# A change to a kernel

A Trainium2 kernel in raw Bass. Each change is traced through the code before it is run; then its result is given, and at the end why.

## The inputs

From the reference program:

~~~python
D_MODEL = 1024
BATCH = 1
SEQ = 1024
DEPTH = 2
DEC_BATCH = 8
DEC_SEQ = 1
PAST_LEN = 256
PAGE_SIZE = 128
N_MIXERS = 2
N_A_LAYERS = (DEPTH + 1) // 2
N_B_LAYERS = DEPTH // 2
WINDOWS = (128, 512, 2048)
DILATIONS = (1, 4, 16)
N_GROUPS = 3
A_HEADS = 8
A_HEAD_DIM = 64
A_BLOCK = 128
R_HEADS = 4
R_QK_DIM = D_MODEL // R_HEADS
R_V_DIM = 2 * R_QK_DIM
R_CHUNK = 128
FFN_HIDDEN = ((8 * D_MODEL + 3 * 256 - 1) // (3 * 256)) * 256
ROPE_THETA = 10000.0
EPS = 1e-6
kernel_name = "dilated_window_retention_hybrid_step"
_drawn_inputs = setup_inputs
def setup_inputs(seed: int = 0) -> dict:
    key = jax.random.key(seed)
    ks = jax.random.split(key, 24)
    f32 = jnp.float32
    def nrm(k, shape, scale):
        return scale * jax.random.normal(k, shape, f32)
    a_width = A_HEADS * A_HEAD_DIM
    r_in = R_HEADS * (2 * R_QK_DIM + 2 * R_V_DIM)
    return {
        "x_prompt": nrm(ks[0], (BATCH, SEQ, D_MODEL), 1.0),
        "x_sample": nrm(ks[1], (DEC_BATCH, DEC_SEQ, D_MODEL), 1.0),
        "cache_kv_g0": nrm(ks[2], (N_A_LAYERS, DEC_BATCH, min(WINDOWS[0], PAST_LEN), 2, A_HEADS, A_HEAD_DIM), 1.0),
        "cache_kv_g1": nrm(ks[3], (N_A_LAYERS, DEC_BATCH, min(WINDOWS[1], PAST_LEN), 2, A_HEADS, A_HEAD_DIM), 1.0),
        "cache_kv_g2": nrm(ks[4], (N_A_LAYERS, DEC_BATCH, min(WINDOWS[2], PAST_LEN), 2, A_HEADS, A_HEAD_DIM), 1.0),
        "state_retention": nrm(ks[5], (N_B_LAYERS, DEC_BATCH, R_HEADS, R_QK_DIM, R_V_DIM), 1.0),
        "mix_norm": 1.0 + nrm(ks[6], (DEPTH, D_MODEL), 0.1),
        "ffn_norm": 1.0 + nrm(ks[7], (DEPTH, D_MODEL), 0.1),
        "a_w_qkv": nrm(ks[8], (N_A_LAYERS, D_MODEL, N_GROUPS * 3 * a_width), D_MODEL ** -0.5),
        "a_q_norm": 1.0 + nrm(ks[9], (N_A_LAYERS, N_GROUPS, A_HEAD_DIM), 0.1),
        "a_k_norm": 1.0 + nrm(ks[10], (N_A_LAYERS, N_GROUPS, A_HEAD_DIM), 0.1),
        "a_w_o": nrm(ks[11], (N_A_LAYERS, a_width, D_MODEL), a_width ** -0.5),
        "r_w_in": nrm(ks[12], (N_B_LAYERS, D_MODEL, r_in), D_MODEL ** -0.5),
        "r_out_norm": 1.0 + nrm(ks[13], (N_B_LAYERS, R_HEADS, R_V_DIM), 0.1),
        "r_w_o": nrm(ks[14], (N_B_LAYERS, R_HEADS * R_V_DIM, D_MODEL), (R_HEADS * R_V_DIM) ** -0.5),
        "f_w_gate": nrm(ks[15], (DEPTH, D_MODEL, FFN_HIDDEN), D_MODEL ** -0.5),
        "f_w_up": nrm(ks[16], (DEPTH, D_MODEL, FFN_HIDDEN), D_MODEL ** -0.5),
        "f_w_down": nrm(ks[17], (DEPTH, FFN_HIDDEN, D_MODEL), FFN_HIDDEN ** -0.5),
    }
def setup_inputs(seed=0):
    import zlib
    import numpy as np
    out = dict(_drawn_inputs(seed))
    spreads = {}
    factors = {'a_q_norm': 2.956}
    for name, (base, spread) in spreads.items():
        noise = np.random.default_rng([zlib.crc32(name.encode()), seed]).standard_normal(out[name].shape)
        drawn = base * np.exp(spread * noise) if base else spread * noise
        out[name] = __import__('jax').numpy.asarray(drawn.astype(out[name].dtype))
    for name, factor in factors.items():
        out[name] = (out[name] * factor).astype(out[name].dtype)
    return out
~~~

## The kernel

This version passes the check below. Parts that the changes do not touch are left out, as marked.

~~~python
from contextlib import ExitStack
import concourse.bass as bass
from concourse import mybir
F32 = mybir.dt.float32
F32R = mybir.dt.float32r
ALU = mybir.AluOpType
ACT = mybir.ActivationFunctionType
AX = mybir.AxisListType
P = 128
D = 1024
KC = D // P
NS, NP = 8, 1024
T = NS + NP
TG = 3
TS = T // TG
MT = 1 + NP // P
UW = 2048
HC = UW // KC
G, H, DH = 3, 8, 64
AW = H * DH
# ... lines 21 to 25 left out
SLOTS = 3
CS = 3
RS = 4
QKV_J, WO_J, FFN_J, R1_J, RO_J = 6 * MT, 8 * TG, 12 + 8 * TG, 12 + 2 * MT + 12, 8 * TG
J_QKV = 0
J_WO = J_QKV + G * QKV_J
J_FFN0 = J_WO + WO_J
J_R1 = J_FFN0 + FG * FFN_J
J_RO = J_R1 + RH * R1_J
J_FFN1 = J_RO + RH * RO_J
U_QKV = 0
U_WO = U_QKV + 6 * G
U_FFN0 = U_WO + 3
U_R1 = U_FFN0 + 3 * FG
U_RO = U_R1 + 6 * RH
U_FFN1 = U_RO + 3 * RH
UNITS = U_FFN1 + 3 * FG
AU = G * NP // P
M_ORDER = (1, 2, 0, 3, 4, 5, 6, 7, 8)
PAIRS = 3 * G
TILES = PAIRS * MT
QB, RW = 3, 3
AT_PIECES = [2 if a // 8 == 2 else 1 for a in range(AU)]
AT_PREV = [1 <= a < 8 or 8 <= a < 16 and a % 2 == 1 for a in range(AU)]
QS = 4
HEAD_ORDER = (2, 4, 3, 5, 0, 6, 1, 7)
TURN_ORDER = (1, 2, 0, 3)
EXP_ORDER = (2, 3, 4, 5, 0, 1, 6, 7)
T_ORDER = (1, 2, 0)
C_ORDER = (2, 3, 4, 5, 6, 7, 0, 1)
OUT_TILES = [(0, 1, 2), (3, 4, 5), (6, 7)]
def free(j, i=0, per=0):
# ... lines 58 to 63 stand in the diff
    return 2 * MT * (n // MT) + 6 * (n % MT // 3) + n % 3 + 4
def tile_stores(n):
    return 4 if M_ORDER[n % MT] == 0 else 1
def stores_to(n, b):
    return sum(tile_stores(x) for x in range(b, n, QB))
def r_stores_to(n, b):
    return sum(4 if x == 6 + M_ORDER.index(0) else 1 for x in range(b, n, RW))
def r_stored(h, n):
    b = n % RW
    return h * (16 * r_stores_to(27, b)) + 16 * (r_stores_to(n, b) + 1)
def tile_columns(m):
    return 0 if m == 0 else NS + P * (m - 1)
def trunk(nc, x, w, c, kv_cache, state_in, y, kv_p, kv_s, ret_p, ret_s, scratch):
    qkv_dram, acc_dram, q_dram, k_dram, v_dram, g_dram = scratch
    ctx = ExitStack()
    def sb(name, shape, dt=F32, scope=None):
        return (scope or ctx).enter_context(nc.sbuf_tensor(name, shape, dt))
    def sem(name):
        return ctx.enter_context(nc.semaphore(name))
    xT = sb("xT", [P, KC, T])
    raw = sb("raw", [P, SLOTS, UW])
    wH = sb("wH", [P, SLOTS, UW], F32R)
    wL = sb("wL", [P, SLOTS, UW], F32R)
    gains = sb("gains", [P, 4, KC])
    small = sb("small", [P, 2])
# ... lines 89 to 91 left out
    ident = sb("ident", [P, P])
    tokn = sb("tokn", [P, 4, MT])
    ron = sb("ron", [P, RH, 4])
    top = ExitStack()
    oH = sb("oH", [P, 4, T], F32R, top)
    oL = sb("oL", [P, 4, T], F32R, top)
    top.close()
    top = ExitStack()
    yH = sb("yH", [P, 4, T], F32R, top)
    yL = sb("yL", [P, 4, T], F32R, top)
    top.close()
    top = ExitStack()
    ropeC = sb("ropeC", [P, MT, DH], scope=top)
    ropeS = sb("ropeS", [P, MT, DH], scope=top)
    qkg = sb("qkg", [P, 2 * G, DH], scope=top)
    junk = sb("junk", [P, AW], scope=top)
# ... lines 108 to 113 left out
    ot = sb("ot", [P, QB, AW], scope=top)
# ... lines 115 to 117 left out
    cosR = sb("cosR", [P, T], scope=top)
    sinR = sb("sinR", [P, T], scope=top)
    B = ExitStack()
    hidH = sb("hidH", [P, 2, T], F32R, B)
    hidL = sb("hidL", [P, 2, T], F32R, B)
    B.close()
    B = ExitStack()
    rw = sb("rw", [P, RW, 2 * TS], scope=B)
    un = sb("un", [P, 4, TS], scope=B)
    xs2 = sb("xs2", [P, KC, NS], scope=B)
    B.close()
    top.close()
    top = ExitStack()
    sb("top", [P, 2 * T], scope=top)
    sb("top_hidden", [P, 4 * T], scope=top)
    gt = sb("gt", [P, 3, TS], scope=top)
    ur = sb("ur", [P, 3, TS], scope=top)
    A = ExitStack()
    hH = sb("hH", [P, KC, T], F32R, A)
    hL = sb("hL", [P, KC, T], F32R, A)
    B = ExitStack()
    xs0 = sb("xs0", [P, KC, NS], scope=B)
    B.close()
    sq = sb("sq", [P, 4, TS], scope=A)
    acc = sb("acc", [P, T], scope=A)
    rt = sb("rt", [P, TG, TS], scope=A)
    A.close()
    A = ExitStack()
    bS = sb("bS", [P, 2, NS, H], scope=A)
    bl = sb("bl", [NS * H, 4], scope=A)
    B = ExitStack()
# ... lines 149 to 162 stand in the diff
    cw = sb("cw", [P, 2, G, H], scope=B2)
    cm = sb("cm", [P, 4, H], scope=B2)
    cp = sb("cp", [P, AW], scope=B2)
    bV = sb("bV", [P, NS, 2, AW], scope=B2)
    B2.close()
    B.close()
    B = ExitStack()
    bP = sb("bP", [NS * H, 2 * P], scope=B)
    bM = sb("bM", [P, NS, NS * H], scope=B)
    bT = sb("bT", [P, 2, NS, NS * H], scope=B)
    bD = sb("bD", [P, AW // 2], scope=B)
    bE = sb("bE", [P, 2, NS], scope=B)
    bA = sb("bA", [P, AW // 2], scope=B)
    B.close()
    A.close()
    A = ExitStack()
    kd = sb("kd", [P, 2, 2, P], scope=A)
    qd = sb("qd", [P, 2, 2, P], scope=A)
    sT = sb("sT", [P, 2, P], scope=A)
    state = sb("state", [P, 2, RV], scope=A)
    rsq = sb("rsq", [P, 4, P], scope=A)
    rr = sb("rr", [P, 2, P], scope=A)
    ry = sb("ry", [P, 2, 4, P], scope=A)
    zS = sb("zS", [P, RS, 2, RV], scope=A)
    zV = sb("zV", [P, RS, RV], scope=A)
# ... lines 188 to 209 left out
    ps = ctx.enter_context(nc.psum_tensor("ps", [P, 8, 512], F32))
# ... lines 211 to 218 left out
    table_loaded = sem("table_loaded")
# ... lines 220 to 225 left out
    stored = [sem(f"stored{b}") for b in range(QB)]
# ... lines 227 to 232 left out
    aqk_loaded = [sem(f"aqk_loaded{b}") for b in range(QS)]
    av_loaded = [sem(f"av_loaded{b}") for b in range(QS)]
# ... lines 235 to 275 left out
    def tok(t):
        return slice(t * TS, (t + 1) * TS)
# ... lines 278 to 281 left out
    with nc.Block() as block:
        @block.gpsimd
        def _(pool):
            for s in range(SLOTS):
                if s == 2:
                    pool.wait_ge(x_loaded[TG - 1], 16)
                if s == 0:
                    pool.dma_start(raw[:, 0, 0:2 * AW], w[0, :, 0:2 * AW]).then_inc(w_first, 16)
                    pool.dma_start(raw[:, 0, 2 * AW:UW], w[0, :, 2 * AW:UW]).then_inc(raw_loaded[0], 16)
# ... lines 291 to 308 left out
            for u in range(3, U_WO + SLOTS):
                pp, part = (u - SLOTS) // 2, (u - SLOTS) % 2
                pool.wait_ge(lo_ready[u % SLOTS], u // SLOTS)
                pool.wait_ge(job_done, 2 * MT * pp + tile_done(M_ORDER.index(0)) - 3 * (1 - part))
# ... lines 313 to 340 left out
                load(h, 0, first)
                load(h, 1, first)
                for ch in range(8):
                    pool.wait_ge(rsq_ready, h * 8 + (ch + 1))
                    pool.tensor_tensor(rsq[:, 0:2, :], rsq[:, 0:2, :], rsq[:, 2:4, :], ALU.add).then_inc(rsq_half, 1)
                    pool.wait_ge(rsq_half, h * 8 + (ch + 1))
                    pool.tensor_tensor(rsq[:, 0, :], rsq[:, 0, :], rsq[:, 1, :], ALU.add).then_inc(rsq_added, 1)
                load(h, 2, first)
            square_sums(3)
            with pool.Fori(first + RH, UNITS // SLOTS) as r:
                for s in range(SLOTS):
                    load(r, s)
        @block.sync
        def _(sp):
            sp.dma_start(gains[:, :, :], c["gains"]).then_inc(x_loaded[0], 16)
            sp.dma_start(xT[:, 0:4, tok(0)], x[:, 0:4, tok(0)]).then_inc(x_loaded[0], 16)
            sp.dma_start(xT[:, 4:KC, tok(0)], x[:, 4:KC, tok(0)]).then_inc(x_second, 16)
            sp.dma_start(xT[:, :, tok(1)], x[:, :, tok(1)]).then_inc(x_loaded[1], 16)
            for dst, src in ((small[:, :], c["small"]), (ident[:, :], c["ident"]),
                             (ropeC[:, :, :], c["ropeC"]), (ropeS[:, :, :], c["ropeS"]), (qkg[:, :, :], c["qkg"])):
                sp.dma_start(dst, src).then_inc(const_loaded, 16)
            sp.dma_start(xT[:, :, tok(2)], x[:, :, tok(2)]).then_inc(x_loaded[2], 16)
            for r, m in enumerate(M_ORDER):
                if r >= 3:
                    sp.wait_ge(row_sum, r - 2)
# ... lines 366 to 374 stand in the diff
                else:
                    sp.wait_ge(drained[n % NB], n // NB + 2)
                dst = qkv_dram[pp // 3, pp % 3, :, :]
                if m == 0:
                    for j in range(4):
                        sp.dma_start(dst[0:NS, j * P:(j + 1) * P], ot[32 * j:32 * j + NS, b, 0:P]).then_inc(stored[b], 16)
                else:
# ... lines 382 to 401 stand in the diff
                        (slice(0, 64), 1, kv_cache[1][b, :, cols].rearrange("(l r) n -> l r n", r=4)[:, 0, :]),
                        (slice(64, 80), 1, kv_cache[2][b, :, cols].rearrange("(l r) n -> l r n", r=16)[:, 0, :]),
                        (slice(80, 83), 1, qkv_dram[:, 1 + s, b, :]))
            def sample_load(b):
                if b >= 2:
                    sp.wait_ge(b_scored, b - 1)
                for part, tl, src in cache_rows(b, 0):
                    sp.dma_start(bK[part, b % 2, tl, :], src).then_inc(b_loaded[b % 2], 16)
                for part, tl, g in ((slice(0, P), 0, 0), (slice(0, 64), 1, 1), (slice(64, 80), 1, 2)):
# ... lines 411 to 419 stand in the diff
                sp.wait_ge(stored[b], 16 * (stores_to(TILES, b) + 1))
            sample_load(0)
            sample_load(1)
            for a in range(AU):
                sp.wait_ge(acc_ready, a + 1)
                for part, dst in pieces(acc_dram[a // 8], a):
                    sp.dma_start(dst, al[part, a % 2, :, :].rearrange("p h n -> p (h n)")).then_inc(acc_stored[a % 2], 16)
                if 1 <= a and a + QS - 1 < AU:
                    at_load(a + QS - 1, (2,), av_loaded)
                if a + QS < AU:
                    at_load(a + QS, (0, 1), aqk_loaded)
                if 2 <= a + 1 < NS:
                    sample_load(a + 1)
                if a == NS + 2:
                    sp.wait_ge(b_scored, NS)
                    sp.dma_start(bM[:, :, :], c["blockmask"]).then_inc(table_loaded, 16)
                    sp.dma_start(bD[:, :], c["diagmask"]).then_inc(table_loaded, 16)
                    sp.dma_start(bE[:, :, :], c["select"]).then_inc(table_loaded, 16)
            for k in range(2):
                sp.wait_ge(acc_stored[k], 16 + 16 * sum(AT_PIECES[k::2]))
            def cb_load(m):
                rows = slice(C_ORDER[m] * P, (C_ORDER[m] + 1) * P)
                sp.dma_start(cb[:, m % CS, :, :, :].rearrange("p g h n -> p g (h n)"),
                             acc_dram[:, rows, :].rearrange("g p n -> p g n")).then_inc(cb_loaded[m % CS], 16)
            def bv_load(b):
                for part, tl, src in cache_rows(b, 1):
                    sp.dma_start(bV[part, b, tl, :], src).then_inc(bv_loaded[b // 2], 16)
# ... lines 447 to 456 left out
            for g in range(G):
                sp.dma_start(kv_s[g][:, 0:kv_s[g].shape[1] - 1, :], kv_cache[g][:, 1:, :]).then_inc(copied, 16)
            for g in range(G):
                n = kv_p[g].shape[0]
                for s in range(2):
                    sp.dma_start(kv_p[g][:, s, :], qkv_dram[g, 1 + s, T - n:T, :]).then_inc(copied, 16)
                    sp.dma_start(kv_s[g][:, kv_s[g].shape[1] - 1, s * AW:(s + 1) * AW], qkv_dram[g, 1 + s, 0:NS, :]).then_inc(copied, 16)
            sp.wait_ge(job_done, J_FFN0)
            sp.dma_start(cosR[:, :], c["cosR"]).then_inc(table_loaded, 16)
            sp.dma_start(sinR[:, :], c["sinR"]).then_inc(table_loaded, 16)
            sp.dma_start(ron[:, :, :], c["ron"]).then_inc(table_loaded, 16)
            def r1_stores(h):
# ... lines 469 to 476 left out
                for v, m in enumerate(M_ORDER):
                    sp.wait_ge(v_ready, h * MT + (v + 1))
# ... lines 479 to 496 left out
            def chunk_load(h, ch):
                k, c_ = ch % RS, chunk_slot(ch)
                head = bass.ds(h, 1)
                cols = slice(NS + ch * P, NS + (ch + 1) * P)
# ... lines 501 to 527 left out
            def chunk_loads(h, first=False):
# ... lines 529 to 531 left out
                if first:
                    sp.dma_start(eye[:, :, :, :], c["eye"]).then_inc(table_loaded, 16)
                    sp.dma_start(gsel[:, :], c["gsel"]).then_inc(table_loaded, 16)
# ... lines 535 to 573 left out
            sp.wait_ge(copied, 16 * (G + 4 * G + TG - 1 + KC))
# ... lines 575 to 578 left out
        def _(act):
# ... lines 580 to 605 left out
            for k in range(KC):
# ... lines 607 to 612 left out
                if k < 4:
                    hi = act.activation(wH[:, 0, k * AW:(k + 1) * AW], raw[:, 0, k * AW:(k + 1) * AW], ACT.Copy)
# ... lines 615 to 624 left out
            for n in range(TILES):
                pp, m, b = n // MT, M_ORDER[n % MT], n % NB
                if n % MT == 0:
                    cut_hi(2 * pp + 2, 2 * MT * pp)
                if n % MT == 6:
                    cut_hi(2 * pp + 3, 2 * MT * pp + 15)
                if n < MT and n + 3 < MT:
# ... lines 632 to 634 left out
                if pp % 3 < 2:
# ... lines 636 to 643 left out
                    if n < MT:
# ... lines 645 to 650 left out
                else:
                    if n == 2 * MT:
                        act.wait_ge(tok_ready, 1)
                    act.wait_ge(stored[n % QB], 16 * (stores_to(n, n % QB) + 1))
                    act.activation(ot[:, n % QB, 0:heads * DH], ps[:, b, 0:heads * DH], ACT.Copy, scale=tokn[:, 2, m:m + 1]).then_inc(drained[b], 1)
                if n == MT - 1:
                    act.activation(tokn[:, 3, :], tokn[:, 0, :], ACT.Sqrt, scale=1.0 / EPS).then_inc(tok_root, 1)
            for b in range(QB):
                act.wait_ge(stored[b], 16 * (stores_to(TILES, b) + 1))
            for b in range(NB):
                act.sem_inc(drained[b], G * QKV_J // NB - len(range(b, TILES, NB)))
            def queries(f):
                act.wait_ge(q_turned, f + 1)
                if f:
                    act.wait_ge(s_done, 2 * f)
                act.activation(aq[:, :, :], ps[:, 0, :].rearrange("p (c t) -> p c t", c=4), ACT.Copy).then_inc(aq_ready, 1)
            def exps(f, xs):
                for x in xs:
                    w_ = sc[:, f % 2, x, (0 if AT_PREV[f] else P):2 * P]
                    act.activation(w_, w_, ACT.Exp, bias=al[:, f % 2, x, DH:DH + 1],
                                   accum_out=al[:, f % 2, x, DH + 1:DH + 2]).then_inc(p_ready, 1)
            def turned_odd(a, n):
                q = TURN_ORDER[n]
                act.wait_ge(p_turned, 4 * a + n + 1)
                src = ps[:, 7, :].rearrange("p (x h t) -> p x h t", x=2, h=2)
                if AT_PREV[a]:
# ... lines 677 to 683 stand in the diff
            queries(0)
            queries(1)
            exps_half(0, 0)
            exps_half(0, 1)
            for a in range(AU):
                turned_odd(a, 1)
                turned_odd(a, 3)
                if a + 2 < AU:
                    queries(a + 2)
                if a + 1 < AU:
                    exps_half(a + 1, 0)
                    exps_half(a + 1, 1)
            act.wait_ge(b_step, 2)
            act.activation(bP[:, 0:211], bP[:, 0:211], ACT.Exp, bias=bl[:, 0:1], accum_out=bl[:, 1:2]).then_inc(b_exp, 1)
            cut_hi(U_WO + 2, J_WO)
            def tile_exp(m):
                act.wait_ge(c_max, 3 * m + 3)
                act.activation(cw[:, m % 2, :, :], cw[:, m % 2, :, :], ACT.Exp).then_inc(cw_exp, 1)
            tile_exp(0)
            for m in range(NP // P):
                act.wait_ge(c_step, 4 * m + 4)
                for hh in range(H):
                    part = cb[:, m % CS, 2, hh, 0:DH]
                    mult = act.activation(part, part, ACT.Copy, scale=cw[:, m % 2, 2, hh:hh + 1])
                mult.then_inc(cw_exp, 1)
                if m + 1 < NP // P:
                    tile_exp(m + 1)
                if m:
                    act.wait_ge(co_turned, m)
                    cols = slice(NS + C_ORDER[m - 1] * P, NS + (C_ORDER[m - 1] + 1) * P)
                    act.activation(oH[:, :, cols], ps[:, 6, :].rearrange("p (c t) -> p c t", c=4), ACT.Copy).then_inc(o_hi, 1)
            act.wait_ge(co_turned, NP // P)
            cols = slice(NS + C_ORDER[-1] * P, NS + (C_ORDER[-1] + 1) * P)
# ... lines 717 to 746 left out
            def r1_head(h, first):
                def unit_cut(u):
                    cut_hi(U_R1 + u + 2, J_R1 + (0, 6, 12, 12 + 15, 12 + 2 * MT, 18 + 2 * MT)[u], h, 6, R1_J)
# ... lines 750 to 754 left out
                if first:
                    act.wait_ge(ms_done, 1)
                    act.activation(tokn[:, 3, :], ps[:, 6, 0:2 * MT].rearrange("p (m a) -> p m a", a=2)[:, :, 0], ACT.Sqrt, bias=epsb,
# ... lines 758 to 771 left out
                for u in range(2):
                    unit_cut(4 + u)
                    for q in range(6):
                        jj = 12 + 2 * MT + u * 6 + q
                        act.wait_ge(drained[jj % NB], drain(J_R1 + jj, h, R1_J))
                        act.activation(rw[:, n % RW, 0:TS], rw[:, n % RW, 0:TS], ACT.Silu).then_inc(silu_done, 1)
                        if first and u == 0 and q == 0:
                            act.wait_ge(table_loaded, 16 * 8)
# ... lines 780 to 844 left out
        def _(pe):
# ... lines 846 to 850 left out
            def token_sums():
                for m in range(MT):
                    c0 = tile_columns(m)
                    for p0, p1 in [(0, P)] if m else [(32 * j, 32 * j + 32) for j in range(4)]:
                        mm = pe.matmul(ps[p0:p1, 6, 2 * m:2 * m + 2], acc[:, c0:c0 + p1 - p0], ones[:, 0:2], start=True, stop=True)
                mm.then_inc(ms_done, 1)
# ... lines 857 to 859 left out
            def passes(out, lhs, rhs, base=None):
                n = len(lhs)
                for k in range(n):
                    if base is not None:
                        pe.wait_ge(h_lo, base + k + 1)
                    for q, (a, b) in enumerate(((0, 0), (0, 1), (1, 0))):
                        mm = pe.matmul(out, lhs[k][a], rhs[k][b], start=(k == 0 and q == 0), stop=(k == n - 1 and q == 2))
                return mm
# ... lines 868 to 870 left out
            def tile_part(s, part, m, b, xs, base=None):
                c0 = tile_columns(m)
                if m == 0:
                    for kc in range(part * 4, part * 4 + 4):
                        for j in range(4):
                            mm = pe.matmul(ps[32 * j:32 * j + NS, b, 0:P], xs[:, kc, :], raw[:, s, kc % 4 * AW + j * P:kc % 4 * AW + (j + 1) * P],
                                           start=(kc == 0), stop=(kc == KC - 1))
                    return mm
                for kc in range(part * 4, part * 4 + 4):
                    if base is not None:
                        pe.wait_ge(h_lo, base + kc + 1)
                    if base == 0 and part:
                        pe.wait_ge(dve_first, kc - 2)
                    for q, (x_, w_) in enumerate(((hH, wH), (hH, wL), (hL, wH))):
                        mm = pe.matmul(ps[:, b, :], x_[:, kc, c0:c0 + P], w_[:, s, kc % 4 * AW:(kc % 4 + 1) * AW],
                                       start=(kc == 0 and q == 0), stop=(kc == KC - 1 and q == 2))
                return mm
# ... lines 888 to 901 left out
                            passes(ps[:, b, 0:TS], wv, [[x_[:, k, tok(t)] for x_ in (oh, ol)] for k in range(4)])\
                                .then_inc(job_done, 1)
                            j += 1
                            if n and j - j0 == 2 * KC + 4:
                                sums(n, 0)
                if n:
                    sums(n, 1)
            pe.wait_ge(dve_first, 1)
            for _ in range(24):
                pe.matmul(ps[:, 7, 0:P], ones[:, :], ones[:, :], start=True, stop=True)
            for pp in range(PAIRS):
                for a in range(3):
                    for part in range(2):
                        if a == 0 and pp:
                            unit_ready(2 * pp + part)
                        for n in range(MT * pp + 3 * a, MT * pp + 3 * a + 3):
                            m, b = M_ORDER[n % MT], n % NB
                            if part == 0:
                                if pp == 0 and n > 3:
                                    pe.wait_ge(h_lo, ((tile_columns(m) + P - 1) // TS + 1) * KC)
                                pe.wait_ge(drained[b], n // NB + 1)
                            tile_part((2 * pp + part) % SLOTS, part, m, b, xs0, {0: 0, 3: KC}.get(n)).then_inc(job_done, 1)
            def turn(f):
                k = f % QS
                pe.wait_ge(aqk_loaded[k], 32 * sum(AT_PIECES[k:f + 1:QS]))
# ... lines 927 to 938 stand in the diff
                pe.wait_ge(ak_ready, f + 1)
                if f:
                    pe.wait_ge(s_masked, 4 * f)
                for n, x in enumerate(HEAD_ORDER):
                    rows = slice(x // 4 * DH, (x // 4 + 1) * DH)
                    if n == 4 and f >= 2:
                        pe.wait_ge(acc_ready, f - 1)
                    for hf in ((0, 1) if AT_PREV[f] else (1,)):
                        mm = pe.matmul(ps[:, 2 + x // 2, (x % 2) * 256 + hf * P:(x % 2) * 256 + (hf + 1) * P],
                                       aq[rows, x % 4, :], ak[rows, (f + 1 + hf) % 2, x % 4, :], start=True, stop=True)
                    if n in (3, 7):
                        mm.then_inc(s_done, 1)
            def turn_p(a, n):
                q = TURN_ORDER[n]
                pe.wait_ge(p_ready, 8 * a + 2 * n + 2)
                if a or n >= 2:
                    pe.wait_ge((pt_ready, pt_ready2)[n % 2], 2 * a + n // 2)
                for x in (2 * q, 2 * q + 1):
                    for hf in ((0, 1) if AT_PREV[a] else (1,)):
                        mm = pe.transpose(ps[:, 6 + n % 2, (x % 2) * 256 + hf * P:(x % 2) * 256 + (hf + 1) * P],
                                          sc[:, a % 2, x, hf * P:(hf + 1) * P], ident[:, :])
                mm.then_inc(p_turned, 1)
            def values(a):
                k = a % QS
                halves = (0, 1) if AT_PREV[a] else (1,)
                pe.wait_ge(av_loaded[k], 16 * sum(AT_PIECES[k:a + 1:QS]))
                if a + 1 < AU:
                    pe.wait_ge(s_masked, 4 * (a + 1) + 3)
                for n, q in enumerate(TURN_ORDER):
                    pe.wait_ge((pt_ready, pt_ready2)[n % 2], 2 * a + n // 2 + 1)
                    for x in (2 * q, 2 * q + 1):
# ... lines 970 to 976 stand in the diff
                pe.wait_ge(drained[b], drain(J_WO - NB + b))
            turn(0)
            scores(0)
            turn(1)
            for a in range(AU):
                if a + 1 < AU:
                    scores(a + 1)
                for n in range(4):
                    turn_p(a, n)
                if a + 2 < AU:
                    turn(a + 2)
                values(a)
            pe.wait_ge(b_scored, NS)
            pe.wait_ge(acc_ready, AU)
            pe.transpose(ps[0:64, 3, 0:P], bS[:, 0, :, :].rearrange("p b h -> p (b h)"), ident[:, :])
            pe.transpose(ps[0:64, 3, P:P + 83], bS[0:83, 1, :, :].rearrange("p b h -> p (b h)"), ident[0:83, 0:83]).then_inc(b_turned, 1)
            pe.wait_ge(b_step, 4)
            pe.transpose(ps[:, 4, 0:64], bP[:, 0:P], ident[0:64, 0:64])
            pe.transpose(ps[0:83, 4, 64:128], bP[:, P:P + 83], ident[0:64, 0:64]).then_inc(b_pturned, 1)
            def combined(m):
                pe.wait_ge(co_ready, m + 1)
                if m:
                    pe.wait_ge(o_lo, m)
                for p in range(4):
                    mm = pe.transpose(ps[:, 6, p * P:(p + 1) * P], cp[:, p * P:(p + 1) * P], ident[:, :])
                mm.then_inc(co_turned, 1)
# ... lines 1003 to 1005 left out
                for rows, tl in ((slice(0, P), 0), (slice(0, 83), 1)):
                    for half in range(2):
                        mm = pe.matmul(ps[64 * half:64 * half + 64, 7, 0:AW // 2], bT[rows, tl, m, :], bV[rows, m, tl, half * (AW // 2):(half + 1) * (AW // 2)],
                                       start=(m == 0 and tl == 0), stop=(m == NS - 1 and tl == 1))
                if m == NS - 1:
                    mm.then_inc(b_pv, 1)
            def mixed(n):
# ... lines 1013 to 1018 left out
                if n == 14:
                    pe.wait_ge(b_diag, 1)
                    for p in range(4):
                        mm = pe.matmul(ps[:, 7, p * NS:(p + 1) * NS], bA[:, p % 2 * P:(p % 2 + 1) * P], bE[:, p // 2, :], start=True, stop=True)
                    mm.then_inc(b_out, 1)
# ... lines 1024 to 1058 left out
            def r1_head(h, first):
                jj = 0
                for u in (0, 1, 2, 4, 5):
                    s = unit_ready(U_R1 + u, h, 6)
                    if u == 2:
                        for a in range(3):
                            for part in range(2):
                                if a == 0 and part == 1:
                                    unit_ready(U_R1 + 3, h, 6)
                                for v in range(3 * a, 3 * a + 3):
                                    if part == 0 and v < NB:
                                        bank_free(J_R1 + 12 + v, h, R1_J)
                                    if part == 0 and v >= NB:
                                        pe.wait_ge(v_ready, h * MT + (v - NB + 1))
                                    tile_part((U_R1 + 2 + part) % SLOTS, part, M_ORDER[v], v % NB, xs2).then_inc(job_done, 1)
                        jj += 2 * MT
                    else:
                        if u == 4:
                            pe.wait_ge(v_ready, h * MT + (MT - 2))
                        for x, t in enumerate(T_ORDER):
                            for f in range(2):
# ... lines 1080 to 1084 left out
                                if u == 4 and x == 0:
                                    pe.wait_ge(v_ready, h * MT + (MT - 1 + f))
# ... lines 1087 to 1092 left out
            def ro_head(h, last):
                for q in range(NB):
                    pe.wait_ge(drained[q], free(J_RO + q, h, RO_J))
                def keys(ch):
# ... lines 1097 to 1100 left out
                    for f in range(2):
                        mm = pe.transpose(ps[:, 0, f * P:(f + 1) * P], rkT[:, c_, f, :], ident[:, :])
                    mm.then_inc(k_up, 1)
                    pe.wait_ge(sT_ready, h * 8 + (ch + 1))
                    for f in range(2):
                        mm = pe.matmul(ps[:, 1, 0:P], rkT[:, c_, f, :], rqT[:, c_, f, :], start=(f == 0), stop=(f == 1))
                    mm.then_inc(rs_done, 1)
# ... lines 1108 to 1112 left out
                def samples(b):
# ... lines 1114 to 1117 left out
                    for f in range(2):
                        for j in range(4):
                            mm = pe.matmul(ps[32 * j:32 * j + 32, 7, 0:P], zm[:, f, b, :], zS[:, b % RS, f, j * P:(j + 1) * P],
                                           start=(b == 0 and f == 0), stop=(b == NS - 1 and f == 1))
                    mm.then_inc(z_read, 1)
                keys(0)
                for ch in range(8):
# ... lines 1125 to 1136 left out
                    for f in range(2):
                        mm = pe.matmul(ps[:, 2 + f, :], kd[:, k, f, :], rv[:, chunk_slot(ch), :], start=(ch == 0), stop=True, skip_group_check=True)
                    mm.then_inc(up_done, 1)
                    pe.wait_ge(sT_ready, h * 8 + (ch + 2))
                    for e in range(4):
                        mm = pe.matmul(ps[:, 4 + k, e * P:(e + 1) * P], rv[:, chunk_slot(ch), e * P:(e + 1) * P], sT[:, k, :],
                                       start=(ch == 0), stop=True, skip_group_check=True)
                    mm.then_inc(ro_done, 1)
# ... lines 1145 to 1149 left out
                def before(n):
# ... lines 1151 to 1154 left out
                    if n == 2:
                        pe.wait_ge(st_ready, h * 16 + 16)
                        pe.wait_ge(zl_step, h * 2 + 1)
                        pe.wait_ge(table_loaded, 16 * 10)
# ... lines 1159 to 1161 left out
                    if n == 5:
# ... lines 1163 to 1165 left out
                        pe.transpose(ps[:, 6, 0:P], zo[:, :], ident[:, :]).then_inc(zo_turned, 1)
# ... lines 1167 to 1176 left out
        def _(dve):
# ... lines 1178 to 1195 left out
            for b in range(QB):
                dve.sem_inc(stored[b], 16)
# ... lines 1198 to 1204 left out
            def samples_scaled(part):
                k4 = slice(part * 4, part * 4 + 4)
                tt(xs0[:, k4, :], xT[:, k4, 0:NS], gains[:, 0, k4].rearrange("p (k a) -> p k a", a=1).broadcast_to([P, 4, NS]), ALU.mult)
            def block_low(u, k):
                cols = slice(k * AW, (k + 1) * AW)
# ... lines 1210 to 1236 left out
            for n in range(TILES):
                pp, m, b = n // MT, M_ORDER[n % MT], n % NB
                if n % MT == 0:
                    cut_lo(2 * pp + 2)
                if n % MT == 6:
                    cut_lo(2 * pp + 3)
                if n < MT:
# ... lines 1244 to 1247 left out
                if n == MT:
# ... lines 1249 to 1251 left out
                    continue
                k, heads = qk_tiles % 2, 2 if m == 0 else H
                dve.wait_ge(root_q, qk_tiles + 1)
                dve.reciprocal(ri[:, k, 0:heads], rq[:, k, 0:heads]).then_inc(rope_step, 1)
                dve.wait_ge(rope_step, steps + 1)
                for h in range(heads):
                    stt(out=qn[:, h, :], in0=ps[:, b, h * DH:(h + 1) * DH], scalar=ri[:, k, h:h + 1],
                        in1=qkg[:, pp // 3 * 2 + pp % 3, :], op0=ALU.mult, op1=ALU.mult)\
                        .then_inc(drained[b] if h == heads - 1 else rope_step, 1)
                steps += heads
                dve.wait_ge(rope_step, steps)
                dve.wait_ge(drained[b], n // NB + 2)
                tt(qc[:, 0:heads, :], qn[:, 0:heads, :], ropeC[:, m:m + 1, :].broadcast_to([P, heads, DH]), ALU.mult).then_inc(rope_step, 1)
                for a in range(2):
                    tt(qs[:, 0:heads, a * 32:(a + 1) * 32], qn[:, 0:heads, (1 - a) * 32:(2 - a) * 32],
                       ropeS[:, m:m + 1, a * 32:(a + 1) * 32].broadcast_to([P, heads, 32]), ALU.mult).then_inc(rope_step, 1)
                steps += 3
                dve.wait_ge(rope_step, steps)
                dve.wait_ge(stored[n % QB], 16 * (stores_to(n, n % QB) + 1))
                tt(ot[:, n % QB, 0:heads * DH].rearrange("p (h d) -> p h d", h=heads), qc[:, 0:heads, :], qs[:, 0:heads, :], ALU.add)\
                    .then_inc(rope_done, 1)
                qk_tiles += 1
            def keys(f):
                dve.wait_ge(k_turned, f + 1)
                dve.tensor_copy(ak[:, f % 2, :, :], ps[:, 1, :].rearrange("p (c t) -> p c t", c=4)).then_inc(ak_ready, 1)
# ... lines 1277 to 1282 stand in the diff
                       mask.rearrange("p (x w) -> p x w", x=1).broadcast_to([P, 2, 2 * P - w0]), ALU.add).then_inc(s_masked, 1)
            def maxima(f, half):
                k, w0 = f % 2, 0 if AT_PREV[f] else P
                if half == 0:
                    dve.wait_ge(acc_stored[k], 16 + 16 * sum(AT_PIECES[k:f:2]))
                dve.wait_ge(s_masked, 4 * f + 2 * half + 2)
                for q in TURN_ORDER[2 * half:2 * half + 2]:
                    x = slice(2 * q, 2 * q + 2)
                    mx = dve.tensor_reduce(al[:, k, x, DH:DH + 1], sc[:, k, x, w0:2 * P], AX.X, ALU.max, negate=True)
                mx.then_inc(m_ready, 1)
            def turned_even(a, n):
                q = TURN_ORDER[n]
                dve.wait_ge(p_turned, 4 * a + n + 1)
                src = ps[:, 6, :].rearrange("p (x h t) -> p x h t", x=2, h=2)
                if AT_PREV[a]:
                    dve.tensor_copy(pt[:, 2 * q:2 * q + 2, :, :], src).then_inc(pt_ready, 1)
                else:
                    dve.tensor_copy(pt[:, 2 * q:2 * q + 2, 1, :], src[:, :, 1, :]).then_inc(pt_ready, 1)
            def sample_scores(b):
                for tl, n, done in ((0, P, b_red), (1, 83, b_scored)):
# ... lines 1303 to 1309 stand in the diff
                maxima(0, half)
            keys(1)
            for a in range(AU):
                if a + 1 < AU:
                    masked(a + 1, 0)
                turned_even(a, 0)
                if a + 1 < AU:
                    masked(a + 1, 1)
                turned_even(a, 2)
                if a + 2 < AU:
                    keys(a + 2)
                if a + 1 < AU:
                    maxima(a + 1, 0)
                    maxima(a + 1, 1)
                dve.wait_ge(pv_done, a + 1)
                dve.tensor_copy(al[:, a % 2, :, 0:DH], ps[:, 2, :].rearrange("p (x d) -> p x d", x=H)).then_inc(acc_ready, 1)
                if 1 <= a <= NS:
                    sample_scores(a - 1)
            def low_o(m):
                dve.wait_ge(o_hi, m + 1)
                cols = slice(NS + C_ORDER[m] * P, NS + (C_ORDER[m] + 1) * P)
                tt(oL[:, :, cols], ps[:, 6, :].rearrange("p (c t) -> p c t", c=4), oH[:, :, cols], ALU.subtract).then_inc(o_lo, 1)
            def weights(m):
                c_, k = m % CS, m % 2
                dve.wait_ge(cb_loaded[c_], 16 * (m // CS + 1))
                tt(cm[:, 0, :], cb[:, c_, 0, :, DH], cb[:, c_, 1, :, DH], ALU.min).then_inc(c_max, 1)
# ... lines 1336 to 1338 left out
                tt(cw[:, k, :, :], cm[:, 1:2, :].broadcast_to([P, G, H]), cb[:, c_, :, :, DH], ALU.subtract).then_inc(c_max, 1)
            def normed_weights(m):
# ... lines 1341 to 1348 left out
                tt(cw[:, k, :, :], cw[:, k, :, :], cm[:, 3:4, :].broadcast_to([P, G, H]), ALU.mult).then_inc(c_step, 1)
# ... lines 1350 to 1359 left out
            dve.wait_ge(table_loaded, 16 * 5)
# ... lines 1361 to 1410 left out
            tt(bA[:, :], ps[:, 7, 0:AW // 2], bD[:, :], ALU.mult).then_inc(b_diag, 1)
# ... lines 1412 to 1462 left out
            def r1_head(h, first):
                n = 0
                for u, scale in ((0, 1.0), (1, RQ ** -0.5)):
                    cut_lo(U_R1 + u + 2, h, 6)
                    for x, t in enumerate(T_ORDER):
# ... lines 1468 to 1472 left out
                        if first and u == 0:
                            recip(2, x)
                            dve.wait_ge(table_loaded, 16 * 8)
# ... lines 1476 to 1501 left out
                for u in range(2, 6):
# ... lines 1503 to 1505 left out
                    for q in range(6):
                        jj = 12 + 2 * MT + (u - 4) * 6 + q
                        n = 6 + MT + (u - 4) * 6 + q
# ... lines 1509 to 1514 left out
            def ro_head(h, last):
# ... lines 1516 to 1526 left out
                def y_low(ch):
                    dve.wait_ge(y_hi, h * 8 + (ch + 1))
                    cols = slice(NS + ch * P, NS + (ch + 1) * P)
# ... lines 1530 to 1539 left out
                for ch in range(8):
# ... lines 1541 to 1545 left out
                    if ch == 0:
                        dve.wait_ge(zqg_loaded, h * 48 + 48)
                        dve.wait_ge(table_loaded, 16 * 10)
                        for f in range(2):
                            for r in range(4):
                                mm = tt(zm[:, f, :, r * NS:(r + 1) * NS], zq[:, 0, f, :].rearrange("p (a b) -> p b a", a=1).broadcast_to([P, NS, NS]),
                                        eye[:, :, r, :], ALU.mult)
                            mm.then_inc(zm_ready, 1)
# ... lines 1554 to 1593 left out
def weight_units(a_w_qkv, a_w_o, r_w_in, r_w_o, f_w_gate, f_w_up, f_w_down):
# ... lines 1595 to 1613 left out
    def wide(w, c0):
        for half in range(2):
            put(w[half * 4 * P:(half + 1) * 4 * P, c0:c0 + AW].reshape(4, P, AW).transpose(1, 0, 2))
    for c0 in range(0, 3 * G * AW, AW):
# ... lines 1618 to 1631 left out
def tables():
    import numpy as np
    f = np.float32
    def angles(pos, half):
        inv = (10000.0 ** (-np.arange(half, dtype=f) / f(half)).astype(np.float64)).astype(f)
# ... lines 1637 to 1641 left out
    cols = np.stack([np.arange(P) % 32] + [tile_columns(m) + np.arange(P) for m in range(1, MT)], 1)
# ... lines 1643 to 1645 left out
    out["cosR"], out["sinR"] = cos.T, sin.T
    i = np.arange(P)
    ok_self = i[None, :] <= i[:, None]
    out["maskP"] = np.where(np.concatenate([i[None, :] >= i[:, None], ok_self], 1), 0.0, -1e38)
    out["maskD"] = np.where(ok_self & (i[None, :] // 64 == i[:, None] // 64), 0.0, -1e38)
    out["ident"] = np.eye(P)
# ... lines 1652 to 1666 left out
    diagonal = h[:, None] == np.arange(AW)[None, :] // DH
    out["diagmask"] = np.concatenate([diagonal[:, :AW // 2], diagonal[:, AW // 2:]], 0)
# ... lines 1669 to 1671 left out
def kernel(x_prompt, x_sample, cache_kv_g0, cache_kv_g1, cache_kv_g2, state_retention,
# ... lines 1673 to 1689 left out
    x_in = given("x", x.T.reshape(KC, P, T).transpose(1, 0, 2))
# ... lines 1691 to 1695 left out
    qk = np.stack([np.asarray(a_q_norm)[0], np.asarray(a_k_norm)[0]], 1).reshape(2 * G, DH)
    c["qkg"] = given("qkg", np.broadcast_to(qk[None], (P, 2 * G, DH)))
    c["ron"] = given("ron", np.asarray(r_out_norm)[0].reshape(RH, 4, P).transpose(2, 0, 1))
    caches = [np.asarray(a)[0] for a in (cache_kv_g0, cache_kv_g1, cache_kv_g2)]
    kv_cache = [given(f"cache{g}", a.reshape(NS, -1, 2 * AW)) for g, a in enumerate(caches)]
    state_in = given("state_in", np.asarray(state_retention)[0])
    y = result("y", (P, KC, T))
    keep = (128, 512, 1024)
    kv_p = [result(f"kv_p{g}", (keep[g], 2, AW)) for g in range(G)]
    kv_s = [result(f"kv_s{g}", (NS, a.shape[1], 2 * AW)) for g, a in enumerate(caches)]
    ret_p = result("ret_p", (RH, RQ, RV))
    ret_s = result("ret_s", (NS, RH, RQ, RV))
    scratch = (kept("qkv_rows", (G, 3, T, AW)), kept("acc_rows", (G, NP, H * (DH + 2))), kept("q_cols", (RH, P, 2, T)),
               kept("k_cols", (RH, P, 2, T)), kept("v_rows", (RH, T, RV)), kept("g_cols", (RH, P, 4, T)))
    trunk(nc, x_in, w, c, kv_cache, state_in, y, kv_p, kv_s, ret_p, ret_s, scratch)
    r = run_bass_kernel_spmd(nc, [arrays], core_ids=[0]).results[0]
    rows = r["y"].transpose(1, 0, 2).reshape(D, T).T
    out = [rows[NS:][None], rows[:NS][:, None]]
    for g in range(G):
# ... lines 1715 to 1719 left out
~~~

## The check

Each version is built for the chip and then run in the instruction-level simulator with its race detector on. The run must end, and the outputs must be finite and agree with the reference within bounds. A version can fail by a data race, a semaphore race, a deadlock, NaN or inf, wrong values, a read of memory that it has not written, or a refusal by the build. The simulator fills memory that was never written with NaN and refuses most reads of bytes that still belong to an earlier tile.

## Change 1, to the kernel above

~~~diff
--- before.py
+++ after.py
@@ -58,6 +58,8 @@
     return i * (per // NB) + (j // NB + 1)
 def drain(j, i=0, per=0):
     return i * (per // NB) + (j // NB + 2)
+def unit_slot(a):
+    return QS - 1 - a % QS
 def chunk_slot(ch):
     return (ch + RS - 1) % RS
 def tile_done(n):
@@ -149,14 +151,15 @@
     bK = sb("bK", [P, 2, 2, AW], scope=B)
     bQ = sb("bQ", [P, 2, 2, AW], scope=B)
     B2 = ExitStack()
-    maskP = sb("maskP", [P, 2 * P], scope=B2)
     maskD = sb("maskD", [P, P], scope=B2)
-    qkv = sb("qkv", [P, QS, 3, AW], scope=B2)
     aq = sb("aq", [P, 4, P], scope=B2)
     ak = sb("ak", [P, 2, 4, P], scope=B2)
     sc = sb("sc", [P, 2, H, 2 * P], scope=B2)
     pt = sb("pt", [P, H, 2, P], scope=B2)
     al = sb("al", [P, 2, H, DH + 2], scope=B2)
+    sb("pad_attention", [P, 460], scope=B2)
+    maskP = sb("maskP", [P, 2 * P], scope=B2)
+    qkv = sb("qkv", [P, QS, 3, AW], scope=B2)
     B2.close()
     B2 = ExitStack()
     cb = sb("cb", [P, CS, G, H, DH + 2], scope=B2)
@@ -366,9 +369,28 @@
                 for part in ([slice(32 * j, 32 * j + 32) for j in range(4)] if m == 0 else [slice(0, P)]):
                     rows = slice(0, 32) if m == 0 else slice(tile_columns(m), tile_columns(m) + P)
                     sp.dma_start(xr[part, r % 3, :], c["x_rows"][rows, :]).then_inc(xr_loaded[r % 3], 16)
+            def pieces(src, a):
+                g, i = a // 8, a % 8
+                if g == 0:
+                    return [(slice(0, P), src[i * P:(i + 1) * P, :])]
+                if g == 1:
+                    return [(slice(0, P), src.rearrange("(l r) n -> r l n", r=4)[i // 2, i % 2 * P:(i % 2 + 1) * P, :])]
+                by_residue = src.rearrange("(l r) n -> r l n", r=16)
+                return [(slice(q * 64, (q + 1) * 64), by_residue[2 * i + q, :, :]) for q in range(2)]
+            def at_load(a, tensors, loaded):
+                for s in tensors:
+                    for part, src in pieces(qkv_dram[a // 8, s, NS:T, :], a):
+                        sp.dma_start(qkv[part, unit_slot(a), s, :], src).then_inc(loaded[a % QS], 16)
             qk_tiles = 0
             for n in range(TILES):
                 pp, m, b = n // MT, M_ORDER[n % MT], n % QB
+                if n == TILES - MT:
+                    for q in range(QB):
+                        sp.wait_ge(stored[q], 16 * (stores_to((G - 1) * 3 * MT, q) + 1))
+                    for a in range(2):
+                        at_load(a, (0, 1), aqk_loaded)
+                        at_load(a, (2,), av_loaded)
+                    sp.dma_start(maskP[:, :], c["maskP"]).then_inc(table_loaded, 16)
                 if pp % 3 < 2:
                     qk_tiles += 1
                     sp.wait_ge(rope_done, qk_tiles)
@@ -382,20 +404,7 @@
                     sp.dma_start(dst[tile_columns(m):tile_columns(m) + P, :], ot[:, b, :]).then_inc(stored[b], 16)
             sp.wait_ge(job_done, J_WO)
             sp.wait_ge(rope_done, G * 2 * MT)
-            sp.dma_start(maskP[:, :], c["maskP"]).then_inc(table_loaded, 16)
             sp.dma_start(maskD[:, :], c["maskD"]).then_inc(table_loaded, 16)
-            def pieces(src, a):
-                g, i = a // 8, a % 8
-                if g == 0:
-                    return [(slice(0, P), src[i * P:(i + 1) * P, :])]
-                if g == 1:
-                    return [(slice(0, P), src.rearrange("(l r) n -> r l n", r=4)[i // 2, i % 2 * P:(i % 2 + 1) * P, :])]
-                by_residue = src.rearrange("(l r) n -> r l n", r=16)
-                return [(slice(q * 64, (q + 1) * 64), by_residue[2 * i + q, :, :]) for q in range(2)]
-            def at_load(a, tensors, loaded):
-                for s in tensors:
-                    for part, src in pieces(qkv_dram[a // 8, s, NS:T, :], a):
-                        sp.dma_start(qkv[part, a % QS, s, :], src).then_inc(loaded[a % QS], 16)
             def cache_rows(b, s):
                 cols = slice(s * AW, (s + 1) * AW)
                 return ((slice(0, P), 0, kv_cache[0][b, :, cols]),
@@ -411,9 +420,7 @@
                     n = part.stop - part.start
                     sp.dma_start(bQ[part, b % 2, tl, :], qkv_dram[g, 0, b, :].partition_broadcast(n)).then_inc(b_loaded[b % 2], 16)
                 sp.dma_start(bQ[80:83, b % 2, 1, :], qkv_dram[:, 0, b, :]).then_inc(b_loaded[b % 2], 16)
-            for b in range(QB):
-                sp.wait_ge(stored[b], 16 * (stores_to((G - 1) * 3 * MT, b) + 1))
-            for a in range(QS):
+            for a in range(2, QS):
                 at_load(a, (0, 1), aqk_loaded)
                 at_load(a, (2,), av_loaded)
             for b in range(QB):
@@ -677,7 +684,7 @@
                     act.activation(pt[:, 2 * q:2 * q + 2, :, :], src, ACT.Copy).then_inc(pt_ready2, 1)
                 else:
                     act.activation(pt[:, 2 * q:2 * q + 2, 1, :], src[:, :, 1, :], ACT.Copy).then_inc(pt_ready2, 1)
-            act.wait_ge(table_loaded, 32)
+            act.wait_ge(table_loaded, 16)
             def exps_half(a, half):
                 act.wait_ge(m_ready, 2 * a + half + 1)
                 exps(a, EXP_ORDER[4 * half:4 * half + 4])
@@ -927,12 +934,12 @@
                 if f:
                     pe.wait_ge(ak_ready, f)
                 for p in range(4):
-                    mm = pe.transpose(ps[:, 1, p * P:(p + 1) * P], qkv[:, k, 1, p * P:(p + 1) * P], ident[:, :])
+                    mm = pe.transpose(ps[:, 1, p * P:(p + 1) * P], qkv[:, unit_slot(f), 1, p * P:(p + 1) * P], ident[:, :])
                 mm.then_inc(k_turned, 1)
                 if f:
                     pe.wait_ge(aq_ready, f)
                 for p in range(4):
-                    mm = pe.transpose(ps[:, 0, p * P:(p + 1) * P], qkv[:, k, 0, p * P:(p + 1) * P], ident[:, :])
+                    mm = pe.transpose(ps[:, 0, p * P:(p + 1) * P], qkv[:, unit_slot(f), 0, p * P:(p + 1) * P], ident[:, :])
                 mm.then_inc(q_turned, 1)
             def scores(f):
                 pe.wait_ge(aq_ready, f + 1)
@@ -970,7 +977,7 @@
                         hd = 2 * (x % 4) + x // 4
                         for hf in halves:
                             mm = pe.matmul(ps[:, 2, x * DH:(x + 1) * DH], pt[:, x, hf, :],
-                                           qkv[:, (k - 1 + hf) % QS, 2, hd * DH:(hd + 1) * DH],
+                                           qkv[:, unit_slot(a - 1 + hf), 2, hd * DH:(hd + 1) * DH],
                                            start=(hf == halves[0]), stop=(hf == 1))
                 mm.then_inc(pv_done, 1)
             for b in range(NB):
@@ -1277,6 +1284,8 @@
             def masked(f, half):
                 w0 = 0 if AT_PREV[f] else P
                 mask = maskD[:, :] if f >= 16 else maskP[:, w0:2 * P]
+                if f == 16 and half == 0:
+                    dve.wait_ge(table_loaded, 32)
                 dve.wait_ge(s_done, 2 * f + half + 1)
                 for q in TURN_ORDER[2 * half:2 * half + 2]:
                     tt(sc[:, f % 2, 2 * q:2 * q + 2, w0:2 * P], ps[:, 2 + q, :].rearrange("p (x w) -> p x w", x=2)[:, :, w0:2 * P],
@@ -1303,7 +1312,7 @@
                     dve.wait_ge(b_prod, 2 * b + tl + 1)
                     dve.tensor_reduce(bS[0:n, tl, b, :], bK[0:n, b % 2, tl, :].rearrange("p (h d) -> p h d", h=H), AX.X, ALU.add)\
                         .then_inc(done, 1)
-            dve.wait_ge(table_loaded, 32)
+            dve.wait_ge(table_loaded, 16)
             keys(0)
             for half in range(2):
                 masked(0, half)
~~~

### Trace

1. Hunks in order.
 - New `unit_slot(a)` = 3 - a % 4.
 - Allocation: in scope B2, `maskP` and `qkv` move behind `al` and a new `pad_attention` of 460 words.
 - SP: `pieces` and `at_load` move up. At `n == TILES - MT`, SP waits on `stored`, loads units 0 and 1, and issues the `maskP` DMA on `table_loaded`. `maskD` stays at its old place.
 - SP: the old `stored` waits go, and the first loads become `range(2, QS)`.
 - ACT's `table_loaded` wait drops from 32 to 16.
 - PE: `turn` and `values` index `qkv` through `unit_slot`.
 - DVE: `masked` waits for 32 at f = 16, and the opening wait drops from 32 to 16.

2. Slot mapping. Units 0, 1, 2, 3, 4 go to slots 3, 2, 1, 0, 3. `values(a)` formerly read `(k - 1 + hf) % QS`, which is unit a-1 for hf = 0 and unit a for hf = 1. It now reads `unit_slot(a - 1 + hf)`, the same units. `at_load` writes `unit_slot(a)` and `turn` reads `unit_slot(f)`. Semaphores stay indexed by `a % QS`, matching PE's `aqk_loaded[k]` and `av_loaded[k]`. For a = 0, `AT_PREV` is False, so only hf = 1 is read. The renaming is consistent.

3. Do early loads of units 0 and 1 read rows already in DRAM? Both are in group 0 (a // 8 = 0). The wait is `stores_to(54, q) + 1` on every `stored[q]`, covering groups 0 and 1. At n = 72, SP has already issued stores up to tile 71 on these semaphores. Increments from tiles 54 to 71 could fill a count for an earlier tile unless the stores to each `ot` buffer are serialized. They are: before rewriting `ot[:, n % QB]`, ACT and DVE wait for `stored` to cover all earlier users of that buffer. The source rows are therefore written.

4. Where do the early destinations lie? Scopes opened after `A.close()` reuse the bytes, so words are counted from the start of A.
 - First use: `hH` is 8 × 1032 = 8256 words, 0 to 8256. `hL` is 8256 to 16512. `xs0` (64 words) is 16512 to 16576. After `B.close()`, `sq` (1376) is 16512 to 17888, `acc` (1032) reaches 18920 and `rt` (1032) reaches 19952.
 - Second use: `bS` 128, `bl` 4, `bK` 2048, `bQ` 2048 give 4228. `maskD` 128, `aq` 512, `ak` 1024, `sc` 4096, `pt` 2048, `al` 1056 and the pad 460 add 9324, giving 13552.
 - `maskP` (256 words) is therefore 13552 to 13808, and `qkv` (6144 words) is 13808 to 19952. The end equals the end of `rt`, so the pad looks computed for that. Alignment rounding could shift this by a few words only.

5. Slots of 1536 words: slot 0 is 13808 to 15344, slot 1 to 16880, slot 2 to 18416, slot 3 to 19952. Early units 0 and 1 use slots 3 and 2, starting at 16880. That is beyond `hL` and beyond `xs0`, which PE still reads for the m = 0 tiles. Only `sq`, `acc` and `rt` lie underneath. Their uses belong to the later norm and token sums; some of those lines are left out. Units 2 and 3 use slots 1 and 0, over `hL` and `xs0`, but load after `sp.wait_ge(job_done, J_WO)`. The reversal of slots keeps the early units off live data.

6. Is the early `maskP` also off live data? Its 13552 to 13808 lies within `hL` (8256 to 16512). The offset in `hL` is 5296 = 5 × 1032 + 136, so it covers kc = 5, columns 136 to 391. `tile_columns(2)` = 136 and `tile_columns(3)` = 264, so these are the columns of token tiles 2 and 3.

7. Does PE still read these after SP issues the DMA? Tiles 72 to 80 are the last pair (pp = 8). `tile_part` runs `((hH, wH), (hH, wL), (hL, wH))` for every prompt tile, reading `hL[:, kc, c0:c0 + P]`. With `M_ORDER` = (1, 2, 0, 3, ...), tile 73 is m = 2 and tile 75 is m = 3. kc = 5 falls in part 1, which runs after the part-0 trips of three tiles. So both tiles read the bytes that `maskP` overwrites.

8. Does some wait hold the DMA until those reads finish? At n = 72 SP has passed the `rope_done` wait for tile 70 (n = 71 is also a K tile, pp = 7, so tile 71 as well). The added waits cover `stored` for tiles below 54. Neither depends on tile 73 or 75. The old DMA stood behind `sp.wait_ge(job_done, J_WO)`, with J_WO = 3 × 54 = 162, meaning every tile part was issued and finished; the move takes `maskP` in front of it. On PE's side nothing ahead of these reads waits for `table_loaded` or stays ahead of SP: `pe.wait_ge(drained[b], n // NB + 1)` bounds only how far PE runs ahead. The DMA write and the PE reads are unordered. If the mask lands first, 0 and -1e38 values also enter the V products.

9. `table_loaded` now counts `maskP` as the first 16 and `maskD` as the second. DVE and ACT wait for 16. SP issues `maskD` after `job_done` and `rope_done`, neither of which follows the waits for 16 or the landing of `maskP`. The Trainium skill's page on DMA says two DMAs in flight on one semaphore can fill a partial count with each other's engine completions. So the wait for 16 could be met by a mix. This is a second fault, arising later, once both masks may be in flight.

10. The wait for 32 at f = 16, half 0, precedes every read of `maskD`, since `masked` uses it only for f >= 16. The later wait for 80 still counts both masks and the three tables, so that part closes.

11. Weighing. The `maskP` write into live `hL` is issued during the last projection pair, with no order against PE's reads at tiles 73 and 75 on any schedule. The mixed semaphore count comes later and depends on both masks being in flight. Wrong values would follow the overwrite but should be preceded by the race report. The forecast is a data race between the `maskP` DMA and PE's reads of `hL`.

Verdict before the run: it fails with a data race (chance of passing: 4 in 100).

### Result

The version failed with a data race.

~~~text
RaceCondition: Single-core race (core 0)
WRITE(maskP) without proper synchronization with prior op READ(hL) which is PE instruction #1874, but this WRITE is only synchronized with PE instructions through #1816. The current op is SDMA packets on HWDGE queue of SP (qSPDynamicHW) engines 0,1,2,3,4,5,6,7,8,9,10,11,12,13,14,15 (#124 on engine 0).
Prior Instruction I-6406 :  PE Matmult out=[dt.float32@ps_set+512:[[4096, 128], [1, 512]]] in=[dt.float32r@wH_set+4608:[[6144, 128], [1, 512]], dt.float32r@hL_set+5296:[[8256, 128], [1, 128]]] start_tensor_calc=False stop_tensor_calc=False tile_size=(128, 128) tile_position=(0, 0) 
Current Instruction I-760 :  SP DMACopy out=[dt.float32@maskP_set:[[256, 128], [1, 256]]] in=[dt.float32@in_maskP_set:[[256, 128], [1, 256]]] queue=qSPDynamicHW mode=Copy oob_is_err=True cce_op=AluOpType.bypass single_packet=False ant_dge_precooked=True  update:S[table_loaded]+=16
~~~

## Trying a fix

Steps 6 to 8: I-760 writes `maskP`; I-6406 reads `hL_set+5296`; ordering reaches PE #1816, not #1874. Swapping allocations puts `maskP` over `rt`. SP waits cure step 9's count and the moved wait for 32, which the three tables at `a == NS + 2` can also fill.

~~~diff
--- before.py
+++ after.py
@@ -159,6 +159,6 @@
     al = sb("al", [P, 2, H, DH + 2], scope=B2)
     sb("pad_attention", [P, 460], scope=B2)
+    qkv = sb("qkv", [P, QS, 3, AW], scope=B2)
     maskP = sb("maskP", [P, 2 * P], scope=B2)
-    qkv = sb("qkv", [P, QS, 3, AW], scope=B2)
     B2.close()
     B2 = ExitStack()
@@ -405,4 +405,5 @@
             sp.wait_ge(job_done, J_WO)
             sp.wait_ge(rope_done, G * 2 * MT)
+            sp.wait_ge(table_loaded, 16)
             sp.dma_start(maskD[:, :], c["maskD"]).then_inc(table_loaded, 16)
             def cache_rows(b, s):
@@ -440,4 +441,5 @@
                 if a == NS + 2:
                     sp.wait_ge(b_scored, NS)
+                    sp.wait_ge(table_loaded, 32)
                     sp.dma_start(bM[:, :, :], c["blockmask"]).then_inc(table_loaded, 16)
                     sp.dma_start(bD[:, :], c["diagmask"]).then_inc(table_loaded, 16)
~~~

The total stays 19952 words. `qkv` starts at 13552, so early slots 2 and 3 begin at 16624, past `xs0`'s end at 16576; `maskP` takes 19696 to 19952. The SP waits order uncounted increments after counted ones and rest only on DMAs already issued, so no deadlock follows. The remaining risk is left-out users of `sq`, `acc` and `rt`. Chance of passing: 88 in 100.

The patched version passed the check.

The run confirms the swap; the patched version was not run on a chip. It cures the overlap, and the early loads stay. The two SP waits add order already there. "Cure step 9's count" is false: `stored[2]` forces `maskP` to land. "Can also fill" is false: `av_loaded[2]`, behind `acc_ready` 11, forces `maskD`. Issuing `maskP` behind `job_done` would also end the overlap, giving up its early load, but both masks would then be issued together, and the opening wait for 16 would need SP's wait for 16 between them.

## Why change 1 failed

The rule, from the message, is that a DMA's write over bytes that another engine has still to read needs an ordering wait. The waits in front of the moved DMA cover earlier tiles only. The passing kernel had `maskP` over `hH` bytes, but loaded it after `job_done` reached J_WO. A chip could be harmed too: the Trainium skill's architecture page calls unsynchronized access to the same memory a real hazard. The run stopped at the race report, so it did not show corrupted V products.

The trace in hindsight. The forecast before the first run was right. Steps 6 to 8 decided it: the offset 5296 and tile 73 agree with the message, which also bears out the overlap that step 4's layout gives.

Step 9 is false in "So the wait for 16 could be met by a mix" and in the second fault drawn from it, which step 11 repeats. What it says of `job_done` and `rope_done` does not decide this, because it leaves out the tile loop. Before `maskD`, SP waits on `drained` for tile 80. ACT drains that tile only after `stored[2]` covers tile 77, whose 128-row store SP issued after `maskP`. By the Trainium skill's DMA page, a store's increment lands after every earlier write of its engine, so `maskP`'s increments have landed.

The wait for 32 is closed in the same way. Before the three tables at a = 10, SP waits for `acc_ready` 11. That follows PE's `av_loaded[2]` wait, which counts unit 2's V load, issued after `maskD` over 128 partitions. Neither SP wait of the patched version is needed, and its run tested neither alone.

Step 5 left the last uses of `sq`, `acc` and `rt` to left-out lines; the pass raised no race there.

To carry over. When a load is moved ahead of the wait that ended a scope's previous use, place each new destination in words against the old tensors and find the last reader and the last writer of exactly those bytes. Before calling two DMAs on one semaphore a mixed count, check whether later DMAs of the same queue on the same engines, waited for in between, already force the first to land.
